# A change to a kernel

A Trainium2 kernel in raw Bass. Each change is traced through the code before it is run; then its result is given, and at the end why.

## The inputs

From the reference program:

~~~python
D_MODEL = 1024
BATCH = 1
SEQ = 512
DEPTH = 2
DEC_BATCH = 8
DEC_SEQ = 4
PAST_LEN = 256
PAGE_SIZE = 128
N_A = DEPTH // 2
N_B = DEPTH - N_A
RWKV_HEAD = 64
RWKV_H = D_MODEL // RWKV_HEAD
LORA_DECAY = 64
LORA_A = 64
LORA_V = 32
LORA_G = 160
GN_EPS = 64e-5
N_HEADS = 16
HEAD_DIM = 64
N_KV = 4
GROUP = N_HEADS // N_KV
CMP_STRIDE = 16
CMP_LEN = 2 * CMP_STRIDE
CMP_HID = 2 * HEAD_DIM
SEL_BLOCK = 64
N_SEL = 16
WINDOW = 512
Q_BLOCK = 64
QROW_BUDGET = 256
D_FF = 2816
RMS_EPS = 1e-6
NEG_INF = -1e30
FORCED_SCORE = 1e4
kernel_name = 'yoco_rwkv7_nsa_macaron_step'
RWKV_PARAMS = ('rw_mu', 'rw_w_rkv', 'rw_w0', 'rw_w1', 'rw_w2', 'rw_a0', 'rw_a1', 'rw_a2',
               'rw_g1', 'rw_g2', 'rw_k_k', 'rw_k_a', 'rw_r_k', 'rw_lnx_w', 'rw_lnx_b', 'rw_w_o')
~~~

The reference program's inputs, by name, type and shape:

~~~text
x_prompt: float32 [1, 512, 1024]
x_sample: float32 [8, 4, 1024]
cache_cs: float32 [20, 128, 4, 4, 64]
cache_win: float32 [8, 256, 2, 4, 64]
state_shift: float32 [1, 8, 1024]
state_wkv: float32 [1, 8, 16, 64, 64]
page_table: int32 [8, 2]
norm_g: float32 [2, 3, 1024]
ffn_w_in: float32 [2, 2, 1024, 5632]
ffn_w_out: float32 [2, 2, 2816, 1024]
rw_mu: float32 [1, 6, 1024]
rw_w_rkv: float32 [1, 3, 1024, 1024]
rw_w0: float32 [1, 1024]
rw_w1: float32 [1, 1024, 64]
rw_w2: float32 [1, 64, 1024]
rw_a0: float32 [1, 1024]
rw_a1: float32 [1, 1024, 64]
rw_a2: float32 [1, 64, 1024]
rw_g1: float32 [1, 1024, 160]
rw_g2: float32 [1, 160, 1024]
rw_k_k: float32 [1, 1024]
rw_k_a: float32 [1, 1024]
rw_r_k: float32 [1, 16, 64]
rw_lnx_w: float32 [1, 1024]
rw_lnx_b: float32 [1, 1024]
rw_w_o: float32 [1, 1024, 1024]
rw_v0: float32 [0, 1024]
rw_v1: float32 [0, 1024, 32]
rw_v2: float32 [0, 32, 1024]
kv_norm_g: float32 [1024]
kv_w: float32 [1024, 1536]
cmp_pos: float32 [2, 32, 64]
cmp_w1: float32 [2, 2048, 128]
cmp_w2: float32 [2, 128, 64]
b_w_in: float32 [1, 1024, 1072]
b_w_o: float32 [1, 1024, 1024]
final_g: float32 [1024]
~~~

## The kernel

This version passes the check below. Parts that the changes do not touch are left out, as marked.

~~~python
import math
from contextlib import ExitStack
import numpy as np
import concourse.bass as bass
from concourse import mybir
F32 = mybir.dt.float32
F32R = mybir.dt.float32r
I32 = mybir.dt.int32
ALU = mybir.AluOpType
ACT = mybir.ActivationFunctionType
AX = mybir.AxisListType.X
P = 128
D = 1024
DT = D // P
SEQ, DEC_B, DEC_T = 512, 8, 4
TOK = SEQ + DEC_B * DEC_T
HALF = TOK // 2
DFF = 2816
FT = DFF // P
FT_IN = (6, 6, 6, 4)
# ... lines 21 to 30 left out
SLOT = DT * TOK
RAW = 2 * D
EV = DT + 1
# ... lines 34 to 36 left out
WH = 6 * SLOT
WL = WH + 2 * RAW
FFN_END = WL + 2 * RAW
XR = 3 * SLOT
QTR = 4 * P
# ... lines 42 to 56 left out
ARENA = 10 * SLOT
# ... lines 58 to 73 left out
STAGES, IN_SLOTS, _k, _ks, _n = {}, {}, 0, 0, 0
def _stages(*stages):
    global _k, _ks, _n
    for name, pairs, split in stages:
        STAGES[name] = (_k, pairs, _ks if split else None)
        IN_SLOTS[name] = _n
# ... lines 80 to 93 left out
def end_of(name):
    return STAGES[name][0] + STAGES[name][1]
# ... lines 96 to 138 left out
    own = t // DEC_T == s // DEC_T
# ... lines 140 to 178 left out
        self.engine, self.sem, self.n = engine, sem, 0
    def do(self, instruction):
        instruction.then_inc(self.sem, 1)
        self.n += 1
        return self.n
    def wait(self, n=None):
        self.engine.wait_ge(self.sem, self.n if n is None else n)
def program(nc, I, O):
    with ExitStack() as ctx:
        def sb(name, shape, dt=F32):
            return ctx.enter_context(nc.sbuf_tensor(name, shape, dt))
        def sem(name):
            return ctx.enter_context(nc.semaphore(name))
        base = -(-nc.sbuf_base // 32) * 32
        arena = sb("arena", [P, ARENA])
        raw = sb("raw", [P, 2, RAW])
# ... lines 195 to 203 left out
        ring_h, ring_l = split_at("ring_h", WH, 7 * QTR), split_at("ring_l", WL, 7 * QTR)
        wh, wl = split_at("wh", WH, 2, RAW), split_at("wl", WL, 2, RAW)
        const = sb("const", [P, C_ALL])
        sg = sb("sg", [P, 2, TOK])
# ... lines 208 to 210 left out
        rr = sb("rr", [P, TOK])
# ... lines 212 to 216 left out
        pst = ctx.enter_context(nc.psum_tensor("banks", [P, 8, 512], F32))
        def ar(off, *shape, p0=0, p1=P):
# ... lines 219 to 226 left out
            elif len(shape) == 4:
                v = v.rearrange("p (a b c d) -> p a b c d", a=shape[0], b=shape[1], c=shape[2])
            return v
# ... lines 230 to 243 stand in the diff
            if f % 2:
                return 2 * j + part
            return [(x, p) for n in range(5) for x, p in ((n, 0), (n - 1, 1)) if 0 <= x < 4].index((j, part))
        def stage_waits(engine, f, j):
            if j >= len(XSTG[f]):
                engine.wait_ge(xop_split, 8 * f + order_of(f, j - len(XSTG[f]), 1) + 1)
# ... lines 250 to 256 left out
        def halves(ap):
            return ap.rearrange("p (h c) -> p h c", h=2)
# ... lines 259 to 311 left out
        landed = [sem("slot0_landed"), sem("slot1_landed")]
        multiplied = [sem("slot0_multiplied"), sem("slot1_multiplied")]
        taken = [sem("set0_taken"), sem("set1_taken")]
        w_hi = [sem("slot0_high"), sem("slot1_high")]
        w_split = [sem("slot0_split"), sem("slot1_split")]
        gate_done = [sem("gate0_done"), sem("gate1_done")]
# ... lines 318 to 324 stand in the diff
        acc_step, xh_done, xn_split, rr_ready = sem("acc_step"), sem("xh_done"), sem("xn_split"), sem("rr_ready")
        gate_scaled = [sem("gate0_scaled"), sem("gate1_scaled")]
# ... lines 327 to 371 left out
        def _(sp):
            def stream(name, src):
                k0, n, _ = STAGES[name]
                with sp.Fori(0, n) as i:
                    for s in range(2):
                        sp.wait_ge(multiplied[s], i + k0)
                        sp.dma_start(raw[:, s, :], src[bass.ds(2 * i + s, 1)].rearrange("o p c -> p (o c)"))\
                            .then_inc(landed[s], 16)
# ... lines 380 to 409 stand in the diff
                for c in "ABCD":
                    a = tiles_before(f"in{c}{f}")
                    stream_split(f"in{c}{f}", I["w_in"][f, a:a + FT_IN["ABCD".index(c)]],
                                 after=after if c == "A" else None)
                    stream_split(f"out{c}{f}", I["w_out"][f], a * P)
            for part in range(4):
                sp.dma_start(hT[:, 2 * part:2 * part + 2], I["x"][:, 2 * part:2 * part + 2])\
                    .then_inc(x_in[part], 16)
# ... lines 418 to 436 left out
        def _(pe):
# ... lines 438 to 441 left out
            def take_split(s, k, ks):
                pe.wait_ge(w_split[s], ks + 1)
                pe.wait_ge(taken[s], k)
            def norm(n, bank=0):
                if n == 0:
                    pe.wait_ge(const_in, 16)
                pe.wait_ge(acc_step, EV * (n + 1))
                for half in range(2):
                    last = mm(pst[:, bank + half, 0:HALF], ones, acc[:, half * HALF:(half + 1) * HALF],
                              start=True, stop=True)
                last.then_inc(sum_done, 1)
# ... lines 453 to 469 left out
            def split_stage(name, ah, al, ready=None, n=None):
                k0, pairs, ks = STAGES[name]
# ... lines 472 to 483 left out
            def eighth(bank, quarter, f, b, js, start, stop):
                for j in js:
                    w = slice((4 * quarter + j) * P, (4 * quarter + j + 1) * P)
                    xh_j, xl_j = xop_h[f][j][:, b, :], xop_l[f][j][:, b, :]
                    for wt, x, first, last in ((ring_h, xh_j, start and j == 0, False), (ring_h, xl_j, False, False),
# ... lines 489 to 534 stand in the diff
            def out_stage(name):
                k0, pairs, ks = STAGES[name]
                f, tiles, hidden = int(name[-1]), FT_IN["ABCD".index(name[3])], hidden_before(name)
                def tile(s, ft):
                    return times(4 * s, s, ft, hh[f][:, ft, :], hl[f][:, ft, :], ft == 0, ft == tiles - 1)
                for x in range(2):
                    pe.wait_ge(hid_done[x], hidden + tiles // 2 - 1)
# ... lines 542 to 1053 left out
        def _(act):
            def split(name, i, s):
                k0, _, ks = STAGES[name]
                cols = cols_of(name)
                act.wait_ge(landed[s], (i + k0) * 16 + 16)
                act.wait_ge(multiplied[s], i + k0)
                act.activation(wh[:, s, 0:cols], raw[:, s, 0:cols], ACT.Copy).then_inc(w_hi[s], 1)
            def pipeline(name, finish, following=None, after=None, begun=False, unroll=False):
                pairs = STAGES[name][1]
                def pair(i, begun=False):
                    if not begun:
                        split(name, i, 1)
                    finish(i, 0)
                    split(name, i + 1, 0)
                    finish(i, 1)
                if begun:
                    pair(0, True)
                if unroll:
                    for i in range(1 if begun else 0, pairs - 1):
                        pair(i)
                else:
                    with act.Fori(1 if begun else 0, pairs - 1) as i:
                        pair(i)
                split(name, pairs - 1, 1)
                finish(pairs - 1, 0)
                if following:
                    following()
# ... lines 1081 to 1102 stand in the diff
                act.activation(wh[:, s, 0:cols_of(name)], raw[:, s, 0:cols_of(name)], ACT.Copy).then_inc(w_hi[s], 1)
            def high(q, t, dst):
                act.activation(dst[:, t, :], hT[:, t, :], ACT.Copy, scale=par(q, t)).then_inc(xh_done, 1)
            def operands(f, q, j):
                stage_waits(act, f, j)
                x = staged(f, j)
                for t, out in ((2 * j, x[:, 0:8:7, :]), (2 * j + 1, x[:, 1:3, :])):
                    act.activation(out, halves(hT[:, t, :]), ACT.Copy, scale=par(q, t)).then_inc(xg_done, 1)
                act.wait_ge(xg_done, 8 * f + 2 * j + 2)
                act.activation(xop_h[f][j][:, 0:3, :], x[:, 0:3, :], ACT.Copy).then_inc(xop_hi, 1)
            def operand_sums(f, j):
                act.wait_ge(xt_done, 4 * f + j + 1)
                act.activation(xop_h[f][j][:, 3:7, :], staged(f, j)[:, 3:7, :], ACT.Copy).then_inc(xop_hi, 1)
# ... lines 1116 to 1127 left out
            def operands_of(name, n, f, q):
                k0 = STAGES[name][0]
                def finish(i, s):
                    j = 2 * i + s
                    act.wait_ge(taken[s], i + k0 + 1)
# ... lines 1133 to 1135 left out
                    operand_sums(f, j)
                return finish
            def norm(n, bank=0):
# ... lines 1139 to 1144 stand in the diff
                def tail(t):
                    s = t % 2
                    act.wait_ge(hid_ready[s], hidden + t // 2 + 1)
# ... lines 1148 to 1181 stand in the diff
                for x, c in enumerate("ABCD"):
                    out, k = f"out{c}{f}", end_of(f"out{c}{f}")
                    in_stage(f"in{c}{f}", out, before if c == "A" else None)
                    if c == "D":
# ... lines 1186 to 1194 stand in the diff
                act.wait_ge(filled[b], seen[b])
# ... lines 1196 to 1201 left out
            for j in range(4):
# ... lines 1203 to 1213 stand in the diff
            ffn(0, 1, before=0)
            norm(1)
            for n, (fn, out) in enumerate(((ACT.Tanh, sg[0:64, 0, :]), (ACT.Copy, sg[0:64, 1, :]),
# ... lines 1217 to 1221 left out
                act.activation(halves(out), pst[0:m, 2 * n:2 * n + 2, 0:HALF], fn).then_inc(lora_act, 1)
# ... lines 1223 to 1230 left out
            k0, pairs, _ = STAGES["v"]
# ... lines 1232 to 1308 left out
            act.activation(halves(gn_rows), empty(0)[32:48, :, 0:HALF], ACT.Sqrt, bias=eps[32:48, 1:2],
                           scale=1.0 / HD).then_inc(emptied[0], 1)
            act.wait_ge(wkv_out, 32)
# ... lines 1312 to 1320 stand in the diff
            for n in range(2 * pairs):
                s = n % 2
                act.wait_ge(multiplied[s], k0 + n // 2 + 1)
                for m in range(2):
                    ins = act.activation(halves(kvT[:, 2 * n + m, :]), bank2(4 * s + 2 * m), ACT.Copy)
                ins.then_inc(taken[s], 1)
# ... lines 1327 to 1355 left out
            for n in range(10):
# ... lines 1357 to 1361 left out
                    dst, m = v_new[:, n - 8, :], 32
# ... lines 1363 to 1375 stand in the diff
                if n == 1:
                    norm(4, 4)
# ... lines 1378 to 1435 left out
            split("bo", 0, 0)
            act.wait_ge(o_taken, DT + 4)
# ... lines 1438 to 1445 stand in the diff
        def _(dve):
            own = Steps(dve, dve_step)
            do = own.do
            def split(name, i, s):
                ks = STAGES[name][2]
                cols = cols_of(name)
                dve.wait_ge(w_hi[s], i + ks + 1)
                dve.tensor_tensor(wl[:, s, 0:cols], raw[:, s, 0:cols], wh[:, s, 0:cols].bitcast(F32), ALU.subtract)\
                   .then_inc(w_split[s], 1)
            def pipeline(name, finish, following=None, after=None, begun=False, unroll=False):
                pairs = STAGES[name][1]
                def pair(i, begun=False):
                    if not begun:
                        split(name, i, 1)
                    finish(i, 0)
                    split(name, i + 1, 0)
                    finish(i, 1)
                if begun:
                    pair(0, True)
                if unroll:
                    for i in range(1 if begun else 0, pairs - 1):
                        pair(i)
                else:
                    with dve.Fori(1 if begun else 0, pairs - 1) as i:
                        pair(i)
                split(name, pairs - 1, 1)
                finish(pairs - 1, 0)
                if following:
                    following()
# ... lines 1475 to 1492 stand in the diff
                dve.tensor_tensor(xop_l[f][j][:, c, :], staged(f, j)[:, c, :],
                                  xop_h[f][j][:, c, :].bitcast(F32), ALU.subtract).then_inc(xop_split, 1)
            def clear(n):
                if n:
                    dve.wait_ge(sum_done, n)
                dve.memset(acc[:], 0.0).then_inc(acc_step, 1)
# ... lines 1499 to 1511 left out
            def norm(n, q, last=False):
                inverse_root(n)
                for ft in range(DT):
                    ins = dve.scalar_tensor_tensor(out=xn[:, ft, :], in0=hT[:, ft, :], scalar=par(q, ft),
                                                   in1=rr[:], op0=ALU.mult, op1=ALU.mult)
                    if last:
                        ins.then_inc(y_done, 1)
                if not last:
                    ins.then_inc(xn_done, 1)
            def in_stage(name, out, before=None):
                f, slots = int(name[-1]), 2 * STAGES[name][1]
                k0, hidden = STAGES[name][0], hidden_before(name)
                def tail(t):
                    s = t % 2
                    dve.wait_ge(hid_hi[s], hidden + t // 2 + 1)
                    dve.tensor_tensor(hl[f][:, t, :], sg[:, s, :], hh[f][:, t, :].bitcast(F32), ALU.subtract)\
# ... lines 1528 to 1564 stand in the diff
                    out, rooted = f"out{c}{f}", 16 * f + 4 * x
                    in_stage(f"in{c}{f}", out, before if c == "A" else None)
                    if c == "D":
                        clear(n)
                        pipeline(out, add(out, 1, 0.5, n, scaled, rooted=rooted), following, begun=True,
# ... lines 1570 to 1577 stand in the diff
                    dve.wait_ge(multiplied[s], i + (k0 + 1))
# ... lines 1579 to 1616 left out
            do(dve.tensor_scalar(const[:, C_PAR + 21 * 8:C_PAR + 22 * 8],
                                 const[:, C_PAR + Q_KA * 8:C_PAR + Q_KA * 8 + 8], -1.0, 1.0, ALU.mult, ALU.add))
# ... lines 1619 to 1630 stand in the diff
            ffn(0, 1, before=lambda: inverse_root(0))
# ... lines 1632 to 1815 left out
            for ft in range(DT):
# ... lines 1817 to 1819 left out
                dve.tensor_tensor(halves(t_r[:, ft, :]), halves(t_r[:, ft, :]), buf, ALU.mult)\
                   .then_inc(emptied[b], 1)
            clear(2)
# ... lines 1823 to 1832 stand in the diff
            ffn(1, 3, before=second_root)
            norm(3, Q_KVN)
# ... lines 1835 to 1845 left out
            dve.wait_ge(vt_ev, 10)
# ... lines 1847 to 1860 stand in the diff
                s = n % 2
                if n + 1 < 2 * pairs:
# ... lines 1863 to 1866 left out
                dve.wait_ge(multiplied[s], k0 + n // 2 + 1)
# ... lines 1868 to 1987 left out
            for ft in range(DT):
                dve.wait_ge(oh_done, ft + 1)
# ... lines 1990 to 1997 stand in the diff
        def _(pool):
            own = Steps(pool, pool_step)
            def operand_sums(f, j):
                x = staged(f, j)
                b11, b21, b22, t1, t2, t3, t4, b12 = (x[:, n, :] for n in range(8))
                pool.wait_ge(xg_done, 8 * f + 2 * j + 1)
                pool.tensor_tensor(t1, b12, b11, ALU.subtract).then_inc(t_step, 1)
                pool.wait_ge(xg_done, 8 * f + 2 * j + 2)
                pool.wait_ge(t_step, 8 * f + 2 * j + 1)
                pool.tensor_tensor(t2, b22, t1, ALU.subtract).then_inc(t_step, 1)
# ... lines 2008 to 2031 stand in the diff
                operand_sums(0, j)
            weight_sums("inA0")
# ... lines 2034 to 2039 left out
                .then_inc(win_out, 16)
# ... lines 2041 to 2047 stand in the diff
            pool.wait_ge(shifts_done, 1)
# ... lines 2049 to 2067 left out
            for ft in range(DT):
# ... lines 2069 to 2073 left out
                                             UU[0:32, o:o + 64].unsqueeze(1).to_broadcast([32, DEC_B, HD]), seq,
                                             ALU.mult)
# ... lines 2076 to 2086 stand in the diff
            pool.wait_ge(multiplied[0], k)
            pool.wait_ge(multiplied[1], k)
# ... lines 2089 to 2112 left out
            pool.wait_ge(taken[1], k)
# ... lines 2114 to 2119 left out
            pool.wait_ge(vt_ev, 10)
# ... lines 2121 to 2131 stand in the diff
            pool.wait_ge(multiplied[1], k)
            pool.dma_start(wgt, I["w_gate"]).then_inc(gate_w_in, 16)
            pool.wait_ge(rr_ready, 5)
            pool.memset(sg[:].rearrange("p a b -> p (a b)")[:, 0:1024], 0.0).then_inc(qbd_zero, 1)
# ... lines 2136 to 2146 left out
            for S in range(PAIRS):
# ... lines 2148 to 2162 left out
                        .then_inc(caches_in, 16)
# ... lines 2164 to 2172 stand in the diff
    lead = w.shape[:-2]
# ... lines 2174 to 2232 left out
    for name, shape in _OUTS.items():
# ... lines 2234 to 2249 left out
~~~

## The check

Each version is built for the chip and then run in the instruction-level simulator with its race detector on. The run must end, and the outputs must be finite and agree with the reference within bounds. A version can fail by a data race, a semaphore race, a deadlock, NaN or inf, wrong values, a read of memory that it has not written, or a refusal by the build. The simulator fills memory that was never written with NaN and refuses most reads of bytes that still belong to an earlier tile.

## Change 1, to the kernel above

~~~diff
--- before.py
+++ after.py
@@ -230,14 +230,17 @@
         hT, xn = ar(H0, DT, TOK), ar(XN, DT, TOK)
         sums_w = ar(SUMS, 4 * QTR)
         up = [ar(WH + 7 * QTR, HALF), ar(WL + 7 * QTR, HALF)]
+        up_both = arena[:, WH + 7 * QTR:WH + 7 * QTR + 4 * RAW].rearrange("p (h c) -> p h c", h=2)[:, :, 0:HALF]
         def raw_part(s, g, half):
             return raw[:, s, :].rearrange("p (g j h c) -> p g h j c", g=2, h=2, c=P)[:, g, half]
         def quarters(ap):
-            n = ap.shape[1] // QTR
-            return ap.rearrange("p (j c) -> p j c", c=P) if n == 1 else ap.rearrange("p (h j c) -> p h j c", h=n, c=P)
-        RAW_PARTS = ((slice(0, 2 * QTR),
-                      lambda s: raw[:, s, 0:D].rearrange("p (j h c) -> p h j c", h=2, c=P)),
-                     (slice(2 * QTR, 3 * QTR), lambda s: raw_part(s, 1, 1)))
+            return ap.rearrange("p (j c) -> p j c", c=P)
+        def weight_part(s, e):
+            return {0: lambda: raw_part(s, 0, 0), 3: lambda: raw_part(s, 0, 1), 5: lambda: raw_part(s, 1, 1)}.get(
+                e, lambda: quarters(sums_w[:, QTR * SUM_AT[e]:QTR * (SUM_AT[e] + 1)]))()
+        SUM_AT = {1: 0, 2: 1, 4: 2, 6: 3}
+        def ring_part(ring, e):
+            return quarters(ring[:, QTR * e:QTR * (e + 1)])
         def staged(f, j):
             return ar(XSTG[f][j % len(XSTG[f])], 8, HALF)
         def order_of(f, j, part):
@@ -318,7 +321,8 @@
         hid_hi = [sem("hidden0_high"), sem("hidden1_high")]
         hid_done = [sem("hidden0_done"), sem("hidden1_done")]
         eighth_done, snap, up_done = sem("eighth_done"), sem("snap"), sem("up_done")
-        sums, sums_hi, sums_split = sem("sums"), sem("sums_high"), sem("sums_split")
+        pool_sums, dve_sums, part_hi, part_split = (
+            sem("pool_sums"), sem("dve_sums"), sem("part_high"), sem("part_split"))
         hid_ready = [sem("hidden0_ready"), sem("hidden1_ready")]
         xg_done, xt_done, xop_hi, xop_split = sem("xg_done"), sem("xt_done"), sem("xop_high"), sem("xop_split")
         t_step = sem("t_step")
@@ -380,30 +384,19 @@
             def stream_split(name, src, c0=0, after=None, free=None):
                 k0, n, ks = STAGES[name]
                 cols = cols_of(name)
-                slots, is_in = IN_SLOTS[name], name.startswith("in")
-                alone = after or free or is_in
                 def one(i, s):
                     sp.wait_ge(w_split[s], i + ks)
-                    if is_in and slots + 2 * i:
-                        sp.wait_ge(sums, 4 * i + 2 * (slots + s) - 2)
-                    elif not is_in:
-                        sp.wait_ge(sums, 2 * (slots + s) - 2)
                     sp.dma_start(raw[:, s, 0:cols],
                                  src[bass.ds(2 * i + s, 1)].rearrange("o p c -> p (o c)")[:, c0:c0 + cols])\
                         .then_inc(landed[s], 16)
-                if alone:
+                if after or free:
                     for s in range(2):
                         if after:
                             sp.wait_ge(multiplied[s], end_of(after))
-                        elif free and s == 1:
+                        elif s == 1:
                             free()
                         one(0, s)
-                if is_in:
-                    for i in range(1, n):
-                        for s in range(2):
-                            one(i, s)
-                    return
-                with sp.Fori(1 if alone else 0, n) as i:
+                with sp.Fori(1 if after or free else 0, n) as i:
                     for s in range(2):
                         one(i, s)
             def stream_ffn(f, after=None):
@@ -489,46 +482,68 @@
                                                (ring_l, xh_j, False, stop and j == 3)):
                         ins = mm(pst[:, bank, 0:HALF], wt[:, w], x, start=first, stop=last, skip_group_check=True)
                 return ins
-            def in_slot(name, i, s, fresh=False, n=None):
+            def in_slot(name, i, s, fresh=False, n=None, opens=False):
                 f = int(name[-1])
                 k0, _, ks = STAGES[name]
                 slot = IN_SLOTS[name] + s
-                x_bank, y_bank, w_bank, z_bank = range(4 * s, 4 * s + 4)
-                take_split(s, i + k0, i + ks)
+                x_bank, w_bank, y_bank, z_bank = range(4 * s, 4 * s + 4)
+                def part(e):
+                    pe.wait_ge(part_split, i * 12 + (6 * slot + min(e, 5) + 1))
+                def snapped(x):
+                    pe.wait_ge(snap, i * 8 + (4 * slot + x))
+                pe.wait_ge(taken[s], i + k0)
                 if s == 1 and n is not None:
                     pe.wait_ge(root_done, n + 1)
+                part(0)
+                if opens:
+                    pe.wait_ge(xop_split, 8 * f + 1)
+                    for bank in (y_bank, z_bank):
+                        eighth(bank, 0, f, 0, [0], True, True)
                 if fresh:
                     for j in range(3):
                         pe.wait_ge(xop_split, 8 * f + order_of(f, j, 0) + 1)
-                        eighth(y_bank, 1, f, 1, [j], True, True)
                         eighth(x_bank, 0, f, 0, [j], True, True)
+                    part(1)
+                    for j in range(3):
                         pe.wait_ge(xop_split, 8 * f + order_of(f, j, 1) + 1)
-                        eighth(w_bank, 2, f, 6, [j], True, True)
+                        eighth(w_bank, 1, f, 5, [j], True, True)
                     pe.wait_ge(xop_split, 8 * f + order_of(f, 3, 0) + 1)
-                    eighth(y_bank, 1, f, 1, [3], True, True)
                     eighth(x_bank, 0, f, 0, [3], True, True).then_inc(eighth_done, 1)
-                    pe.wait_ge(xop_split, 8 * f + 8)
-                    eighth(w_bank, 2, f, 6, [3], True, True).then_inc(eighth_done, 1)
+                    part(3)
+                    snapped(1)
+                    eighth(y_bank, 3, f, 1, range(4), False, True)
+                    pe.wait_ge(xop_split, 8 * f + order_of(f, 3, 1) + 1)
+                    eighth(w_bank, 1, f, 5, [3], True, True).then_inc(eighth_done, 1)
+                    part(2)
+                    eighth(x_bank, 2, f, 4, range(4), False, True).then_inc(eighth_done, 1)
+                    if n is not None:
+                        norm(n, 4)
+                    snapped(3)
+                    part(4)
+                    eighth(x_bank, 4, f, 3, [0], False, True).then_inc(eighth_done, 1)
+                    eighth(x_bank, 4, f, 3, [1, 2, 3], False, True).then_inc(eighth_done, 1)
                 else:
-                    eighth(y_bank, 1, f, 1, range(4), True, True)
                     eighth(x_bank, 0, f, 0, range(4), True, True).then_inc(eighth_done, 1)
-                    eighth(w_bank, 2, f, 6, range(4), True, True).then_inc(eighth_done, 1)
-                pe.wait_ge(sums_split, i * 4 + (2 * slot + 1))
-                pe.wait_ge(snap, i * 8 + (4 * slot + 1))
-                eighth(x_bank, 3, f, 4, range(4), False, True).then_inc(eighth_done, 1)
-                if s == 0 and n is not None:
-                    norm(n, 4)
-                eighth(z_bank, 4, f, 3, range(4), True, True).then_inc(eighth_done, 1)
-                pe.wait_ge(snap, i * 8 + (4 * slot + 2))
-                eighth(x_bank, 5, f, 5, range(4), False, True).then_inc(eighth_done, 1)
-                pe.wait_ge(sums_split, i * 4 + (2 * slot + 2))
-                pe.wait_ge(snap, i * 8 + (4 * slot + 3))
+                    part(1)
+                    eighth(w_bank, 1, f, 5, range(4), True, True).then_inc(eighth_done, 1)
+                    part(2)
+                    snapped(1)
+                    eighth(x_bank, 2, f, 4, range(4), False, True).then_inc(eighth_done, 1)
+                    part(3)
+                    eighth(y_bank, 3, f, 1, range(4), False, True).then_inc(eighth_done, 1)
+                    part(4)
+                    snapped(3)
+                    eighth(x_bank, 4, f, 3, range(4), False, True).then_inc(eighth_done, 1)
+                pe.wait_ge(w_split[s], i + (ks + 1))
+                eighth(w_bank, 5, f, 6, range(4), False, True).then_inc(eighth_done, 1)
+                part(6)
+                snapped(4)
                 eighth(z_bank, 6, f, 2, range(4), False, True).then_inc(multiplied[s], 1)
             def in_stage(name, fresh=False, n=None):
                 pairs = STAGES[name][1]
                 if fresh:
                     for s in range(2):
-                        in_slot(name, 0, s, s == 0, n)
+                        in_slot(name, 0, s, s == 0, n, True)
                 with pe.Fori(1 if fresh else 0, pairs) as i:
                     for s in range(2):
                         in_slot(name, i, s)
@@ -1081,22 +1096,18 @@
                 finish(pairs - 1, 1)
                 if after:
                     after()
-            def weights_a(name, t, used=None):
-                k0, s = STAGES[name][0], t % 2
-                act.wait_ge(landed[s], (k0 + t // 2) * 16 + 16)
+            def weights(name, t, e, used=None):
+                k0, n, s = STAGES[name][0], IN_SLOTS[name] + t, t % 2
+                if e in (0, 3, 5):
+                    act.wait_ge(landed[s], (k0 + t // 2) * 16 + 16)
+                elif e in (1, 4):
+                    act.wait_ge(pool_sums, 2 * n + (1 if e == 1 else 2))
+                else:
+                    act.wait_ge(dve_sums, 2 * n + (1 if e == 2 else 2))
                 if used:
                     used()
-                for c, part in RAW_PARTS:
-                    ins = act.activation(quarters(ring_h[:, c]), part(s), ACT.Copy)
-                ins.then_inc(w_hi[s], 1)
-            def weights_s(name, t, used=lambda g: None):
-                n = IN_SLOTS[name] + t
-                act.wait_ge(sums, 2 * n + 1)
-                used(1)
-                act.activation(ring_h[:, 3 * QTR:6 * QTR], sums_w[:, 0:3 * QTR], ACT.Copy).then_inc(sums_hi, 1)
-                act.wait_ge(sums, 2 * n + 2)
-                used(2)
-                act.activation(ring_h[:, 6 * QTR:7 * QTR], sums_w[:, 3 * QTR:4 * QTR], ACT.Copy).then_inc(sums_hi, 1)
+                act.activation(ring_part(ring_h, e), weight_part(s, e), ACT.Copy)\
+                   .then_inc(w_hi[s] if e == 5 else part_hi, 1)
             def out_weights(name, s):
                 k0 = STAGES[name][0]
                 act.wait_ge(landed[s], k0 * 16 + 16)
@@ -1139,6 +1150,13 @@
                 act.wait_ge(sum_done, n + 1)
                 act.activation(halves(rr[:]), bank2(bank), ACT.Sqrt, bias=eps[:, 0:1], scale=1.0 / D)\
                    .then_inc(root_done, 1)
+            def first_weights(name, k=None):
+                def some(es, s):
+                    def go():
+                        for e in es:
+                            weights(name, 0, e, (lambda: act.wait_ge(multiplied[s], k)) if k is not None else None)
+                    return go
+                return some(range(4), 0), some(range(4, 7), 1)
             def in_stage(name, out, n=None):
                 f, slots = int(name[-1]), 2 * STAGES[name][1]
                 k0, hidden = STAGES[name][0], hidden_before(name)
@@ -1148,34 +1166,42 @@
                     act.activation(hh[f][:, t, :], sg[:, s, :], ACT.Copy).then_inc(hid_hi[s], 1)
                 for t in range(slots):
                     s, k = t % 2, IN_SLOTS[name] + t
-                    x, z = pst[:, 4 * s, 0:HALF], pst[:, 4 * s + 3, 0:HALF]
+                    x, w, y, z = (pst[:, 4 * s + n, 0:HALF] for n in range(4))
+                    def following(e):
+                        if t + 1 < slots:
+                            weights(name, t + 1, e)
+                        elif e == 1:
+                            out_weights(out, 0)
+                        elif e == 5:
+                            out_weights(out, 1)
+                    act.wait_ge(eighth_done, 6 * k + 1)
+                    act.activation(y, x, ACT.Copy).then_inc(snap, 1)
+                    following(0)
+                    if t == 0 and n is not None:
+                        act.wait_ge(acc_step, EV * (n + 1))
                     if hidden + t // 2:
                         act.wait_ge(hid_done[s], hidden + t // 2)
+                    act.wait_ge(eighth_done, 6 * k + 2)
+                    act.activation(sg[:, s, 0:HALF], w, ACT.Copy).then_inc(snap, 1)
+                    following(1)
+                    act.wait_ge(eighth_done, 6 * k + 3)
+                    act.wait_ge(snap, 4 * k + 2)
+                    act.activation(w, x, ACT.Copy).then_inc(snap, 1)
                     if t == 0 and n is not None:
-                        act.wait_ge(acc_step, EV * (n + 1))
-                    act.wait_ge(eighth_done, 5 * k + 1)
-                    act.activation(sg[:, s, 0:HALF], x, ACT.Copy).then_inc(snap, 1)
+                        norm(n, 4)
                     if t:
                         tail(t - 1)
-                    act.wait_ge(eighth_done, 5 * k + 2)
-                    if t + 1 < slots:
-                        weights_a(name, t + 1)
-                    else:
-                        out_weights(out, 0)
-                    act.wait_ge(eighth_done, 5 * k + 3)
-                    act.activation(sg[:, s, HALF:TOK], x, ACT.Copy).then_inc(snap, 1)
-                    if t == 0 and n is not None:
-                        norm(n, 4)
-                    act.wait_ge(eighth_done, 5 * k + 4)
-                    act.activation(up[1], z, ACT.Copy).then_inc(snap, 1)
-                    act.wait_ge(eighth_done, 5 * k + 5)
-                    act.activation(up[0], x, ACT.Copy).then_inc(snap, 1)
-                    if t + 1 < slots:
-                        weights_s(name, t + 1, lambda g, k=k, s=s, m=k0 + t // 2 + 1:
-                                  act.wait_ge(eighth_done, 5 * k + 5) if g == 1 else act.wait_ge(multiplied[s], m))
-                    else:
-                        out_weights(out, 1)
-                    act.wait_ge(gate_scaled[s], hidden + t // 2 + 1)
+                    following(2)
+                    act.wait_ge(eighth_done, 6 * k + 4)
+                    following(3)
+                    act.wait_ge(eighth_done, 6 * k + 5)
+                    act.activation(z, x, ACT.Copy).then_inc(snap, 1)
+                    following(4)
+                    act.wait_ge(eighth_done, 6 * k + 6)
+                    following(5)
+                    act.wait_ge(multiplied[s], k0 + t // 2 + 1)
+                    following(6)
+                    act.wait_ge(taken[s], k0 + t // 2 + 1)
                     act.activation(sg[:, s, :], sg[:, s, :], ACT.Silu).then_inc(gate_done[s], 1)
                 tail(slots - 1)
             def ffn(f, n, following=None, before=None, scaled=None):
@@ -1186,9 +1212,7 @@
                         pipeline(out, squares(out, n, scaled), following, begun=True, unroll=scaled is not None)
                     else:
                         nxt = f"in{'ABCD'[x + 1]}{f}"
-                        pipeline(out, lambda i, s: None,
-                                 lambda: weights_a(nxt, 0, lambda: act.wait_ge(multiplied[0], k)),
-                                 lambda: weights_s(nxt, 0, lambda g: act.wait_ge(multiplied[1], k)), begun=True)
+                        pipeline(out, lambda i, s: None, *first_weights(nxt, k), begun=True)
             seen = [0, 0, 0, 0]
             def empty(b):
                 seen[b] += 1
@@ -1203,11 +1227,12 @@
                 act.wait_ge(x_in[j], 16)
                 operands(0, Q_G00, j)
                 if j == 1:
-                    weights_a("inA0", 0)
+                    weights("inA0", 0, 0)
                 if j:
                     operand_sums(0, j - 1)
             operand_sums(0, 3)
-            weights_s("inA0", 0)
+            for e in range(1, 7):
+                weights("inA0", 0, e)
             for ft in range(DT):
                 square(0, ft, ft % 2)
             act.wait_ge(const_in, 16)
@@ -1312,9 +1337,9 @@
             finish = operands_of("wo", 2, 1, Q_G02)
             for n in range(4):
                 if n == 3:
-                    weights_a("inA1", 0)
+                    first_weights("inA1")[0]()
                 finish(n // 2, n % 2)
-            weights_s("inA1", 0)
+            first_weights("inA1")[1]()
             ffn(1, 3, before=2)
             norm(3)
             k0, pairs, _ = STAGES["kv"]
@@ -1363,13 +1388,14 @@
                 act.activation(dst, pst[0:m, b, 0:256], ACT.Copy).then_inc(vt_ev, 1)
             act.wait_ge(kv_out, 16)
             act.wait_ge(keys_kept, 1)
-            weights_a("inA2", 0)
             for j in range(4):
                 operands(2, Q_G10, j)
+                weights("inA2", 0, j)
                 if j:
                     operand_sums(2, j - 1)
-            weights_s("inA2", 0)
             operand_sums(2, 3)
+            for e in range(4, 7):
+                weights("inA2", 0, e)
             ffn(2, 4, lambda: split("q", 0, 0), scaled=(Q_G11, xh))
             for n in range(1, 2 * STAGES["q"][1]):
                 split("q", n // 2, n % 2)
@@ -1438,8 +1464,7 @@
             for ft in range(DT):
                 act.activation(xh[:, ft, :], oT[:, ft, :], ACT.Copy).then_inc(oh_done, 1)
             pipeline("bo", operands_of("bo", 5, 3, Q_G12),
-                     lambda: weights_a("inA3", 0, lambda: act.wait_ge(multiplied[0], end_of("bo"))),
-                     lambda: weights_s("inA3", 0, lambda g: act.wait_ge(multiplied[1], end_of("bo"))), unroll=True)
+                     *first_weights("inA3", end_of("bo")), unroll=True)
             ffn(3, 6, before=5)
             norm(6)
         @block.vector
@@ -1475,18 +1500,34 @@
                 finish(pairs - 1, 1)
                 if after:
                     after()
-            def weights_a(name, t):
-                ks, s = STAGES[name][2], t % 2
-                dve.wait_ge(w_hi[s], ks + t // 2 + 1)
-                for c, part in RAW_PARTS:
-                    ins = dve.tensor_tensor(quarters(ring_l[:, c]), part(s), quarters(ring_h[:, c].bitcast(F32)),
-                                            ALU.subtract)
-                ins.then_inc(w_split[s], 1)
-            def weights_s(name, t, part):
-                n, c = IN_SLOTS[name] + t, (slice(3 * QTR, 6 * QTR), slice(6 * QTR, 7 * QTR))[part]
-                dve.wait_ge(sums_hi, 2 * n + part + 1)
-                dve.tensor_tensor(ring_l[:, c], sums_w[:, c.start - 3 * QTR:c.stop - 3 * QTR],
-                                  ring_h[:, c].bitcast(F32), ALU.subtract).then_inc(sums_split, 1)
+            def weights(name, t, e):
+                k0, ks, n, s = STAGES[name][0], STAGES[name][2], IN_SLOTS[name] + t, t % 2
+                s3, s2, s1, s4 = (quarters(sums_w[:, QTR * x:QTR * (x + 1)]) for x in range(4))
+                if e == 1:
+                    dve.wait_ge(landed[s], (k0 + t // 2) * 16 + 16)
+                    dve.wait_ge(pool_sums, 2 * n + 1)
+                    if n:
+                        dve.wait_ge(part_split, 6 * n - 3)
+                    dve.tensor_tensor(s2, raw_part(s, 1, 1), s3, ALU.subtract).then_inc(dve_sums, 1)
+                if e == 3:
+                    dve.wait_ge(dve_sums, 2 * n + 1)
+                    if n:
+                        dve.wait_ge(part_split, 6 * n)
+                    dve.tensor_tensor(s4, raw_part(s, 0, 1), s2, ALU.subtract).then_inc(dve_sums, 1)
+                if e == 5:
+                    dve.wait_ge(w_hi[s], ks + t // 2 + 1)
+                else:
+                    dve.wait_ge(part_hi, 6 * n + min(e, 5) + 1)
+                ins = dve.tensor_tensor(ring_part(ring_l, e), weight_part(s, e), ring_part(ring_h, e).bitcast(F32),
+                                        ALU.subtract)
+                ins.then_inc(w_split[s] if e == 5 else part_split, 1)
+            def first_weights(name):
+                def some(es):
+                    def go():
+                        for e in es:
+                            weights(name, 0, e)
+                    return go
+                return some(range(4)), some(range(4, 7))
             def low_operands(f, j, part):
                 c = (slice(0, 3), slice(3, 7))[part]
                 dve.wait_ge(xop_hi, 8 * f + order_of(f, j, part) + 1)
@@ -1528,37 +1569,34 @@
                        .then_inc(hid_done[s], 1)
                 for t in range(slots):
                     s, k, h = t % 2, IN_SLOTS[name] + t, hidden + t // 2 + 1
-                    x, y, w, z = (pst[:, 4 * s + n, 0:HALF] for n in range(4))
-                    g0, g1 = sg[:, s, 0:HALF], sg[:, s, HALF:TOK]
-                    dve.wait_ge(snap, 4 * k + 1)
-                    do(dve.tensor_tensor(g0, y, g0, ALU.add))
+                    x, w = (pst[:, 4 * s + n, 0:HALF] for n in range(2))
+                    def following(e):
+                        if t + 1 < slots:
+                            weights(name, t + 1, e)
+                        elif e == 1:
+                            split(out, 0, 0)
+                        elif e == 5:
+                            split(out, 0, 1)
+                    following(0)
+                    following(1)
                     if t:
                         tail(t - 1)
-                    if t + 1 < slots:
-                        weights_a(name, t + 1)
-                    else:
-                        split(out, 0, 0)
                     if t == 0 and before:
                         before()
+                    following(2)
+                    following(3)
                     dve.wait_ge(snap, 4 * k + 4)
-                    dve.tensor_tensor(up[1], x, up[1], ALU.add).then_inc(up_done, 1)
-                    dve.tensor_tensor(up[0], w, up[0], ALU.add).then_inc(up_done, 1)
+                    dve.tensor_tensor(up[1], x, sg[:, s, 0:HALF], ALU.add).then_inc(up_done, 1)
+                    following(4)
+                    dve.wait_ge(eighth_done, 6 * k + 6)
+                    dve.tensor_tensor(up[0], w, sg[:, s, 0:HALF], ALU.add).then_inc(up_done, 1)
+                    following(5)
                     dve.wait_ge(multiplied[s], k0 + t // 2 + 1)
-                    dve.tensor_tensor(g1, z, g1, ALU.add).then_inc(taken[s], 1)
-                    own.wait()
-                    dve.wait_ge(taken[s], k0 + t // 2 + 1)
-                    dve.tensor_tensor(sg[:, s, :], sg[:, s, :], rr[:], ALU.mult).then_inc(gate_scaled[s], 1)
-                    if t + 1 < slots:
-                        weights_s(name, t + 1, 0)
-                    else:
-                        split(out, 0, 1)
+                    dve.wait_ge(up_done, 2 * k + 2)
+                    dve.tensor_tensor(halves(sg[:, s, :]), pst[:, 4 * s + 2:4 * s + 4, 0:HALF], halves(rr[:]), ALU.mult)                       .then_inc(taken[s], 1)
+                    following(6)
                     dve.wait_ge(gate_done[s], h)
-                    dve.wait_ge(up_done, 2 * k + 2)
-                    dve.tensor_tensor(sg[:, s, 0:HALF], sg[:, s, 0:HALF], up[0], ALU.mult)
-                    dve.tensor_tensor(sg[:, s, HALF:TOK], sg[:, s, HALF:TOK], up[1], ALU.mult)\
-                       .then_inc(hid_ready[s], 1)
-                    if t + 1 < slots:
-                        weights_s(name, t + 1, 1)
+                    dve.tensor_tensor(halves(sg[:, s, :]), halves(sg[:, s, :]), up_both, ALU.mult)                       .then_inc(hid_ready[s], 1)
                 tail(slots - 1)
             def ffn(f, n, following=None, before=None, scaled=None):
                 for x, c in enumerate("ABCD"):
@@ -1570,8 +1608,7 @@
                                  unroll=scaled is not None)
                     else:
                         nxt = f"in{'ABCD'[x + 1]}{f}"
-                        pipeline(out, add(out, 1, 0.5, rooted=rooted), lambda: weights_a(nxt, 0),
-                                 lambda: [weights_s(nxt, 0, p) for p in range(2)], begun=True)
+                        pipeline(out, add(out, 1, 0.5, rooted=rooted), *first_weights(nxt), begun=True)
             def add(name, tiles, factor, n=None, scaled=None, rooted=None, operands=None):
                 k0 = STAGES[name][0]
                 def finish(i, s):
@@ -1619,12 +1656,12 @@
             for j in range(4):
                 low_operands(0, j, 0)
                 if j == 1:
-                    weights_a("inA0", 0)
+                    weights("inA0", 0, 0)
                 if j:
                     low_operands(0, j - 1, 1)
             low_operands(0, 3, 1)
-            for part in range(2):
-                weights_s("inA0", 0, part)
+            for e in range(1, 7):
+                weights("inA0", 0, e)
             for ft in range(DT):
                 sum_square(0, ft, ft % 2)
             dve.wait_ge(const_in, 16)
@@ -1823,10 +1860,9 @@
             finish = add("wo", 2, 1.0, 2, operands=1)
             for n in range(4):
                 if n == 3:
-                    weights_a("inA1", 0)
+                    first_weights("inA1")[0]()
                 finish(n // 2, n % 2)
-            for part in range(2):
-                weights_s("inA1", 0, part)
+            first_weights("inA1")[1]()
             def second_root():
                 inverse_root(2)
                 dve.wait_ge(wkv_out, 32)
@@ -1847,14 +1883,14 @@
             dve.wait_ge(kv_out, 16)
             dve.tensor_copy(ar(KEYS, 4, TOK), kvT[:, 0:4, :]).then_inc(keys_kept, 1)
             dve.wait_ge(keys_kept, 1)
-            weights_a("inA2", 0)
             for j in range(4):
                 low_operands(2, j, 0)
+                weights("inA2", 0, j)
                 if j:
                     low_operands(2, j - 1, 1)
-            for part in range(2):
-                weights_s("inA2", 0, part)
             low_operands(2, 3, 1)
+            for e in range(4, 7):
+                weights("inA2", 0, e)
             ffn(2, 4, lambda: split("q", 0, 0), scaled=(0, Q_G11, xh, xl))
             k0, pairs, _ = STAGES["q"]
             for n in range(2 * pairs):
@@ -1990,8 +2026,7 @@
                 dve.tensor_tensor(xl[:, ft, :], oT[:, ft, :], xh[:, ft, :].bitcast(F32), ALU.subtract)\
                    .then_inc(o_split, 1)
             clear(5)
-            pipeline("bo", add("bo", 2, 1.0, 5, operands=3), lambda: weights_a("inA3", 0),
-                     lambda: [weights_s("inA3", 0, p) for p in range(2)], unroll=True)
+            pipeline("bo", add("bo", 2, 1.0, 5, operands=3), *first_weights("inA3"), unroll=True)
             ffn(3, 6, before=lambda: inverse_root(5))
             norm(6, Q_FIN, last=True)
         @block.gpsimd
@@ -2008,24 +2043,18 @@
                 pool.tensor_tensor(t3, b22, b12, ALU.subtract)
                 pool.wait_ge(t_step, 8 * f + 2 * j + 2)
                 pool.tensor_tensor(t4, b21, t2, ALU.subtract).then_inc(xt_done, 1)
-            def weight_sums(name):
+            def weight_sums(name, slots=slice(None)):
                 k0, pairs, _ = STAGES[name]
-                for t in range(2 * pairs):
+                for t in range(2 * pairs)[slots]:
                     n, s = IN_SLOTS[name] + t, t % 2
-                    a11, a12, a21, a22 = (raw_part(s, g, half) for g in range(2) for half in range(2))
-                    s2, s1, s3, s4 = (quarters(sums_w[:, QTR * x:QTR * (x + 1)]) for x in range(4))
+                    s3, s1 = (quarters(sums_w[:, QTR * x:QTR * (x + 1)]) for x in (0, 2))
                     pool.wait_ge(landed[s], 16 * (k0 + t // 2 + 1))
                     if n:
-                        pool.wait_ge(sums_split, 2 * n - 1)
-                    do(pool.tensor_tensor(s1, a21, a22, ALU.add))
-                    pool.tensor_tensor(s3, a11, a21, ALU.subtract)
-                    own.wait()
-                    pool.tensor_tensor(s2, s1, a11, ALU.subtract).then_inc(sums, 1)
+                        pool.wait_ge(part_split, 6 * n - 4)
+                    pool.tensor_tensor(s3, raw_part(s, 0, 0), raw_part(s, 1, 0), ALU.subtract).then_inc(pool_sums, 1)
                     if n:
-                        pool.wait_ge(sums_split, 2 * n)
-                    pool.wait_ge(sums, 2 * n + 1)
-                    pool.tensor_tensor(s4, a12, s2, ALU.subtract).then_inc(sums, 1)
-            do = own.do
+                        pool.wait_ge(part_split, 6 * n - 1)
+                    pool.tensor_tensor(s1, raw_part(s, 1, 0), raw_part(s, 1, 1), ALU.add).then_inc(pool_sums, 1)
             pool.dma_start(const[:, C_PAR:C_PAR + 21 * 8], I["params"]).then_inc(params_in, 16)
             pool.dma_start(const[:, 0:C_PAR], I["const"]).then_inc(const_in, 16)
             for j in range(4):
@@ -2041,7 +2070,7 @@
             pool.dma_start(O["s_winv"][:, 0:PAST - DEC_T, :], I["win_v"][:, DEC_T:PAST, :]).then_inc(win_out, 16)
             for c in "BCD":
                 weight_sums(f"in{c}0")
-            pool.wait_ge(sums_split, 2 * FT)
+            pool.wait_ge(part_split, 6 * FT)
             pool.dma_start(w_g2a, I["g2"][0:P]).then_inc(lora_in, 16)
             pool.dma_start(w_g2b, I["g2"][P:160]).then_inc(lora_in, 16)
             pool.dma_start(expand, I["expand"]).then_inc(expand_in, 16)
@@ -2076,11 +2105,14 @@
                 ins.then_inc(um_u_ready, 1)
             pool.wait_ge(wkv_ready, DT)
             pool.dma_start(O["s_wkv"], s0T).then_inc(wkv_out, 16)
-            for j in range(4):
+            for j in range(3):
                 operand_sums(1, j)
-            for c in "ABCD":
+            weight_sums("inA1", slice(0, 1))
+            operand_sums(1, 3)
+            weight_sums("inA1", slice(1, None))
+            for c in "BCD":
                 weight_sums(f"in{c}1")
-            pool.wait_ge(sums_split, 4 * FT)
+            pool.wait_ge(part_split, 12 * FT)
             pool.wait_ge(shift_out, 16)
             pool.dma_start(cw1, I["cw1"]).then_inc(cw_in, 16)
             k = end_of("outD1")
@@ -2121,11 +2153,13 @@
             for b in range(DEC_B):
                 pool.dma_start(O["s_winv"][b, PAST - DEC_T:PAST, :], v_new[DEC_T * b:DEC_T * b + DEC_T, 1, :])\
                     .then_inc(win_out, 16)
+            weight_sums("inA2", slice(0, 1))
             for j in range(4):
                 operand_sums(2, j)
-            for c in "ABCD":
+            weight_sums("inA2", slice(1, None))
+            for c in "BCD":
                 weight_sums(f"in{c}2")
-            pool.wait_ge(sums_split, 6 * FT)
+            pool.wait_ge(part_split, 18 * FT)
             pool.dma_start(att, I["att"]).then_inc(att_in, 16)
             k = end_of("outD2")
             pool.wait_ge(multiplied[0], k)
@@ -2164,9 +2198,12 @@
                 if S == DEC_B * NPG:
                     sample_gates()
             pool.dma_start(vwin_c, I["win_v"].rearrange("b (g p) c -> p (b g) c", g=NPG)).then_inc(vwin_in, 16)
-            for j in range(4):
+            for j in range(3):
                 operand_sums(3, j)
-            for c in "ABCD":
+            weight_sums("inA3", slice(0, 1))
+            operand_sums(3, 3)
+            weight_sums("inA3", slice(1, None))
+            for c in "BCD":
                 weight_sums(f"in{c}3")
 def tiles_of(w, group):
     k, n = w.shape[-2:]
~~~

### Trace

1. Hunks in order.
 - Setup: `up_both`, `weight_part`, `ring_part` and `SUM_AT` are added. `sums`, `sums_hi`, `sums_split` become `pool_sums`, `dve_sums`, `part_hi`, `part_split`.
 - SP: `stream_split` drops its waits on `sums` and uses one Fori.
 - PE: `in_slot` takes seven parts in a new order, swaps the w and y banks, adds opening matmuls on y and z, and counts six `eighth_done` per slot.
 - ACT: `weights(name, t, e)` per part; snaps now go to y, sg, w and z inside PSUM.
 - DVE: computes s2 and s4 itself, multiplies y and z by `rr` out of PSUM, and multiplies by `up_both`.
 - Pool: computes only s3 and s1. Slot 0 is hoisted for inA1, inA2 and inA3. `do` is removed.
 - Stage starts (inA0 to inA3) are re-interleaved. The pool's stage-end waits become 6*FT, 12*FT and 18*FT.

2. Is the algebra kept? Write P(a, b) for the product with operand b.
 - Old: C11 = P(a11,0)+P(a12,1). New: y = copy of x, plus quarter 3 (a12) with operand 1. Same.
 - Old U2 = x + P(s2,4), then + P(s3,5). New: w = P(s3,5) is saved in sg, x += P(s2,4) gives U2, and w is reloaded with U2.
 - x += P(s1,3), z = x, z += P(s4,2) is the old `g1`.
 - `up[1]` = x + sg = U2+P(s1,3)+P(s3,5), the old value. `up[0]` = w + sg = U2+P(a22,6)+P(s3,5), the old value.
 - s2 was a21+a22-a11. It is now a22-(a11-a21), which is equal. s4 = a12-s2 is kept. `SUM_AT` {1:0,2:1,4:2,6:3} matches s3, s2, s1, s4.

3. Do the counts meet? `part_split` rises for e=0,1,2,3,4,6, so six per slot, and `min(e,5)+1` gives 1..5 and 6; e=5 uses `w_split`. With slot=2, i=1, e=4 the PE waits 12+12+5=29; the running slot is 4, and 24+5=29. `eighth_done`: x0, w1, x2, y3, x4, w5 make six, and z ends with `multiplied`. The fresh branch also gives six: its fourth increment is on quarter 4 with `[0]`, issued after y's quarter 3. Matmuls complete in order, so `following(3)` may overwrite ring part 3 there. `snap` rises four times per slot. FT=22 slots per f give 6*FT.

4. Does accumulation onto ACT-written data work? The Trainium skill's PSUM page says engine writes do not change the has_written bits, so a non-zero seed is kept only where the bit is already set. On y and z the opening `eighth(bank, 0, f, 0, [0], True, True)` writes columns 0:HALF with start and leaves them set. On w and x the slot's own first matmul does so. Later slots never start a group on y or z, so the bits stay set. Stages B, C and D do not visibly open; they follow an out stage that uses `times(4 * s, ...)`, whose body is left out. If it writes only the banks `4 * s` and `4 * s + 1`, the bits that stage A's opening matmuls set on y and z stay set. `norm(n, 4)` touches banks 4 and 5, which slot 1 restarts itself.

5. PSUM collisions, slot s.
 - ACT copies x to y after count 1; the PE may then write w, but waits `snapped(1)` before x and y.
 - ACT reads w after count 2 while the PE writes x.
 - ACT copies x to w after count 3 while the PE writes y; quarter 4 on x waits `snapped(3)`. The copy over w waits `snap` 4k+2, so w was read first.
 - ACT copies x to z after count 5 while the PE writes w; z waits `snapped(4)`.
 - DVE reads x after snap 4, w after `6 * k + 6`, y and z after `multiplied`.
 - In fresh slot 0 the norm fills banks 4 and 5, and slot 1 waits `root_done` before touching them. No pair meets.

6. Raw reuse: SP now waits only `w_split[s]`. Could the pool still be reading a21? ACT e=4 waits `pool_sums` 2n+2 and precedes e=5 on its queue; DVE's e=5 waits `w_hi`. s2 and s4 come earlier on DVE. So `w_split` covers every raw reader, and e=6 reads only `sums_w`.

7. Reuse of `sums_w`. Pool's s3 waits 6n-4, which is e=1 of slot n-1; DVE's read of s3 for s2 lies before that in its FIFO. s1 waits 6n-1 (e=4). DVE's s2 waits 6n-3 (e=2), and the s4 read of old s2 is closed because DVE's e=6 waits ACT's e=6, which waited `dve_sums`. s4 waits 6n (e=6).

8. Ring reuse. Each `following(e)` on ACT comes after the eighth that read part e; DVE's low part waits `part_hi` (`w_hi` for e=5). At the last slot, out weights of at most 768 columns (6 tiles by 128, with `cols_of` left out) cover parts 0 and half of 1 after count 2, or 4 and half of 5 after count 6 (RAW is four quarters). `first_weights` waits `multiplied[0]` for parts 0..3, exactly wh slot 0, and `multiplied[1]` for the rest. inA1 has no such wait; its predecessor wo shows no split in this loop, so wh is not shown in use.

9. Deadlock at slot t. DVE's `following(1)` waits ACT e=1, behind `hid_done` of slot t-2, which DVE raised in slot t-1. DVE's `tail(t-1)` waits ACT's tail, behind count 3, needing parts 0..2 made in slot t-1. ACT e=2 needs s2, issued by DVE before it waits for e=1. ACT's Silu waits `taken`, and DVE's `following(6)` waits an ACT part issued before that Silu. At t=0 ACT's norm needs the PE norm after count 3, reachable with preloaded parts. The chain moves.

10. inA2 loop: ACT at j=2 waits `dve_sums`, given by DVE `weights("inA2",0,1)` at j=1, which waits ACT e=1 at j=1. Pool does slot 0 first, needing only the landing. inA1: pool needs `operand_sums` 0..2, whose operands ACT made before n=3. Both proceed.

11. sg and `up`. The moved `acc_step` wait still precedes the first sg write. The `rr` multiply waits `up_done` 2k+2 before overwriting sg. `up_both` steps 2*RAW, so its halves are `up[0]` and `up[1]`; its slice ends at 34304+3584=37888, under ARENA=43520. Each new DVE instruction has one PSUM input, and PSUM writes are fp32.

12. Hoisted pool writes for inA2: they formerly followed operands gated by `keys_kept`; the printed waits ahead of them now include `vt_ev` 10 and `landed`. Does SUMS overlap kvT? The offsets and the pool lines before it are left out, so this stays undecided. Other hidden uses of `do` in the pool block are equally unseen; the printed ones are gone.

13. Weighing: no printed line fails. The riskiest new access is PE accumulation onto ACT's copies in y and z, closed by the `opens` matmuls and `snapped`. The remaining doubt is the earlier `sums_w` write in inA2, where a fault would be a data race. A pass is forecast.

Verdict before the run: it passes the check (chance of passing: 71 in 100).

### Result

The version passed the check. It also gave the right result on a Trainium2 chip.

## Why change 1 passed

A near version deadlocked:

~~~text
DeadlockException: Deadlock detected!
simulate(): machine quiescent with 9 timeline(s) still parked — deadlock:
  Core 0: ACT waits for PL, PL waits for ACT.
  The program has branches, so an instruction said to be still to come may never run.
  Core 0: ACT is stuck at I-17355 (Activation, kernel.py:1109): pool_sums (Sem119) is 44 and must be >= 45. PL I-26770 (TensorTensor, kernel.py:2054) would add 1, but comes 6 instructions after I-26761, where PL is stuck; 131 more instructions would add to it.
[cut]
~~~

From that version to this one:

~~~diff
--- before.py
+++ after.py
@@ -2044,7 +2044,7 @@
                 pool.wait_ge(t_step, 8 * f + 2 * j + 2)
                 pool.tensor_tensor(t4, b21, t2, ALU.subtract).then_inc(xt_done, 1)
-            def weight_sums(name):
+            def weight_sums(name, slots=slice(None)):
                 k0, pairs, _ = STAGES[name]
-                for t in range(2 * pairs):
+                for t in range(2 * pairs)[slots]:
                     n, s = IN_SLOTS[name] + t, t % 2
                     s3, s1 = (quarters(sums_w[:, QTR * x:QTR * (x + 1)]) for x in (0, 2))
@@ -2106,7 +2106,10 @@
             pool.wait_ge(wkv_ready, DT)
             pool.dma_start(O["s_wkv"], s0T).then_inc(wkv_out, 16)
-            for j in range(4):
+            for j in range(3):
                 operand_sums(1, j)
-            for c in "ABCD":
+            weight_sums("inA1", slice(0, 1))
+            operand_sums(1, 3)
+            weight_sums("inA1", slice(1, None))
+            for c in "BCD":
                 weight_sums(f"in{c}1")
             pool.wait_ge(part_split, 12 * FT)
@@ -2151,7 +2154,9 @@
                 pool.dma_start(O["s_winv"][b, PAST - DEC_T:PAST, :], v_new[DEC_T * b:DEC_T * b + DEC_T, 1, :])\
                     .then_inc(win_out, 16)
+            weight_sums("inA2", slice(0, 1))
             for j in range(4):
                 operand_sums(2, j)
-            for c in "ABCD":
+            weight_sums("inA2", slice(1, None))
+            for c in "BCD":
                 weight_sums(f"in{c}2")
             pool.wait_ge(part_split, 18 * FT)
@@ -2194,7 +2199,10 @@
                     sample_gates()
             pool.dma_start(vwin_c, I["win_v"].rearrange("b (g p) c -> p (b g) c", g=NPG)).then_inc(vwin_in, 16)
-            for j in range(4):
+            for j in range(3):
                 operand_sums(3, j)
-            for c in "ABCD":
+            weight_sums("inA3", slice(0, 1))
+            operand_sums(3, 3)
+            weight_sums("inA3", slice(1, None))
+            for c in "BCD":
                 weight_sums(f"in{c}3")
 def tiles_of(w, group):
~~~

The likeliest breaking point is the Pool queue at a stage start. With `n = 22` for inA1 slot 0, ACT's `weights("inA1", 0, 1)` waits `pool_sums` ≥ 2·22+1 = 45. It is called through `first_weights("inA1")[0]()` at `n == 3`, ahead of `finish(1, 1)`, which handles operand j = 3.

The near version's Pool ran `operand_sums(1, j)` for all four j first. For j = 3 it waits `xg_done` ≥ 8+6+1 = 15, which ACT gives only after e=1. The message shows ACT at 44, needing 45, with PL's increment queued behind PL's own stuck instruction. PL's wait is cut from the message, so `operand_sums(1, 3)` is likely. The 1 + 131 increments still to come are 2·66, the three later FFN passes.

Here `weight_sums("inA1", slice(0, 1))` stands before `operand_sums(1, 3)`, and the three earlier operand sums need only operands that ACT issues before `n == 3`. inA3 has the same order, because `pipeline` calls `following` before the last `finish`. In inA2, ACT needs s3 at j = 1, so slot 0 precedes all operand sums. For these two the near order was not run past the inA1 stop.

The rule comes from the code and the message: two in-order queues must not each wait on the other's later instruction.

The trace in hindsight. Step 10 decided it for inA1 and inA2; inA3's identical order was not traced. At least two side statements are false:
- Step 1: "snaps now go to y, sg, w and z inside PSUM". sg is SBUF; y, w and z are the PSUM banks.
- Step 11: "Each new DVE instruction has one PSUM input". The two `up` adds and the `rr` multiply have one; the `up_both` multiply and the `weights` subtractions have none.

Steps 4 (`times`), 8 (`cols_of`, wo) and 12 (SUMS against kvT, hidden `do`) rested on left-out lines. The simulator pass settles them for the check: no race over `sums_w`, and the bits on y and z gave right values. The chip's result was right too.

To carry over. When one queue's work is split into parts that wait on another queue's sums, list both queues' instructions in issue order at every stage start, and check that neither waits on something the other issues only after its own wait on a later instruction of the first.
